# Extra first-part matmuls in the opening TensorE products of the first sequence

A Trainium2 kernel in raw Bass, reviewed for correctness before it was run.

## The reference

~~~python
import math
import jax, jax.numpy as jnp
from jax import lax
import numpy as np
D_MODEL = 1024
BATCH = 1
SEQ = 1024
DEPTH = 1
DEC_BATCH = 1
DEC_SEQ = 1024
PAST_LEN = 128
HEAD_DIM = 64
HEADS_PER_GROUP = 4
ATTN_PATTERNS = ((128, 1), (512, 4), (2048, 16))
N_ATTN_HEADS = HEADS_PER_GROUP * len(ATTN_PATTERNS)
ATTN_WIDTH = N_ATTN_HEADS * HEAD_DIM
ATTN_OUT_WIDTH = HEADS_PER_GROUP * HEAD_DIM
ROPE_DIM = HEAD_DIM // 4
ROPE_THETA = 500000.0
POOL_WINDOWS = (2, 4, 8, 16)
POOL_WIDTH = D_MODEL // 2
POOL_GROUP = POOL_WIDTH // len(POOL_WINDOWS)
IN_WIDTH = POOL_WIDTH + 3 * ATTN_WIDTH
D_FF = -(-8 * D_MODEL // (3 * 256)) * 256
BLOCK_Q = 64
NORM_EPS = 1e-6
kernel_name = "gated_pool_dilated_attn_encoder"
def rmsnorm(x, g):
    xf = x.astype(jnp.float32)
    y = xf * lax.rsqrt(jnp.mean(xf * xf, axis=-1, keepdims=True) + NORM_EPS) * g.astype(jnp.float32)
    return y.astype(x.dtype)
def partial_rope(t, pos):
    half = ROPE_DIM // 2
    inv = jnp.asarray(ROPE_THETA ** (-np.arange(half, dtype=np.float32) / half), dtype=jnp.float32)
    ang = pos[:, None] * inv[None, :]
    cos = jnp.cos(ang)[None, :, None, :]
    sin = jnp.sin(ang)[None, :, None, :]
    tf = t.astype(jnp.float32)
    x1 = tf[..., :half]
    x2 = tf[..., half:ROPE_DIM]
    rot = jnp.concatenate([x1 * cos - x2 * sin, x2 * cos + x1 * sin, tf[..., ROPE_DIM:]], axis=-1)
    return rot.astype(t.dtype)
def pool_mixer(u, maps, scale):
    B, S, _ = u.shape
    uf = u.astype(jnp.float32)
    c = jnp.pad(jnp.cumsum(uf, axis=1), ((0, 0), (1, 0), (0, 0)))
    pos = np.arange(S)
    outs = []
    for g, w in enumerate(POOL_WINDOWS):
        sl = slice(g * POOL_GROUP, (g + 1) * POOL_GROUP)
        lo = np.clip(pos - w // 2, 0, S)
        hi = np.clip(pos + w // 2, 0, S)
        cnt = jnp.asarray((hi - lo).astype(np.float32))[None, :, None]
        cg = c[..., sl]
        outs.append((cg[:, hi] - cg[:, lo]) / cnt - uf[..., sl])
    pooled = jnp.stack(outs, axis=2)
    mixed = jnp.einsum('bsgc,gcd->bsgd', pooled, maps.astype(jnp.float32)).reshape(B, S, POOL_WIDTH)
    return (mixed * scale.astype(jnp.float32)).astype(u.dtype)
def dilated_window_attention(q, k, v, window, dilation):
    B, S, H, E = q.shape
    d = dilation
    n = S // d
    R = (window // 2) // d
    qb = math.gcd(n, BLOCK_Q)
    nb = n // qb
    span = qb + 2 * R
    def to_sub(t):
        return t.reshape(B, n, d, H, E).transpose(0, 2, 1, 3, 4)
    qs = to_sub(q).reshape(B, d, nb, qb, H, E)
    pad = ((0, 0), (0, 0), (R, R), (0, 0), (0, 0))
    kp = jnp.pad(to_sub(k), pad)
    vp = jnp.pad(to_sub(v), pad)
    kidx = np.arange(nb)[:, None] * qb + np.arange(span)[None, :]
    kb = kp[:, :, kidx]
    vb = vp[:, :, kidx]
    s = jnp.einsum('bdnqhe,bdnkhe->bdnhqk', qs, kb, preferred_element_type=jnp.float32) * (E ** -0.5)
    rel = np.arange(span)[None, :] - R - np.arange(qb)[:, None]
    key_sub = kidx - R
    mask = (np.abs(rel) <= R)[None] & ((key_sub >= 0) & (key_sub < n))[:, None, :]
    s = jnp.where(jnp.asarray(mask)[None, None, :, None], s, -jnp.inf)
    m = jnp.max(s, axis=-1, keepdims=True)
    p = jnp.exp(s - m)
    den = jnp.sum(p, axis=-1, keepdims=True)
    o = jnp.einsum('bdnhqk,bdnkhe->bdnqhe', p, vb.astype(jnp.float32)) / den.transpose(0, 1, 2, 4, 3, 5)
    lse = (m + jnp.log(den))[..., 0].transpose(0, 1, 2, 4, 3)
    o = o.reshape(B, d, n, H, E).transpose(0, 2, 1, 3, 4).reshape(B, S, H, E)
    lse = lse.reshape(B, d, n, H).transpose(0, 2, 1, 3).reshape(B, S, H)
    return o, lse
def attention_branch(z_attn):
    B, S, _ = z_attn.shape
    q = z_attn[..., :ATTN_WIDTH].reshape(B, S, N_ATTN_HEADS, HEAD_DIM)
    k = z_attn[..., ATTN_WIDTH:2 * ATTN_WIDTH].reshape(B, S, N_ATTN_HEADS, HEAD_DIM)
    v = z_attn[..., 2 * ATTN_WIDTH:].reshape(B, S, N_ATTN_HEADS, HEAD_DIM)
    pos = jnp.arange(S, dtype=jnp.float32)
    q = partial_rope(q, pos)
    k = partial_rope(k, pos)
    outs, lses = [], []
    for g, (w, dil) in enumerate(ATTN_PATTERNS):
        hs = slice(g * HEADS_PER_GROUP, (g + 1) * HEADS_PER_GROUP)
        o, l = dilated_window_attention(q[:, :, hs], k[:, :, hs], v[:, :, hs], w, dil)
        outs.append(o)
        lses.append(l)
    outs = jnp.stack(outs, axis=0)
    alpha = jax.nn.softmax(jnp.stack(lses, axis=0), axis=0)
    merged = jnp.sum(alpha[..., None] * outs, axis=0).reshape(B, S, ATTN_OUT_WIDTH)
    return merged.astype(z_attn.dtype)
def encoder_forward(x, norm_mix, w_in, pool_maps, pool_scale, w_up_pool, w_up_attn, w_gate, b_gate,
                    w_out, norm_ffn, w_ffn_gate, w_ffn_up, w_ffn_down, norm_final):
    for l in range(DEPTH):
        h = rmsnorm(x, norm_mix[l])
        z = h @ w_in[l]
        a = pool_mixer(z[..., :POOL_WIDTH], pool_maps[l], pool_scale[l]) @ w_up_pool[l]
        b = attention_branch(z[..., POOL_WIDTH:]) @ w_up_attn[l]
        gates = jax.nn.sigmoid(h @ w_gate[l] + b_gate[l])
        g_a = gates[..., :D_MODEL]
        g_b = gates[..., D_MODEL:]
        x = x + (g_a * a + g_b * b) @ w_out[l]
        h = rmsnorm(x, norm_ffn[l])
        x = x + (jax.nn.silu(h @ w_ffn_gate[l]) * (h @ w_ffn_up[l])) @ w_ffn_down[l]
    return rmsnorm(x, norm_final)
def setup_inputs(seed: int = 0) -> dict:
    key = jax.random.key(seed)
    ks = jax.random.split(key, 18)
    f32 = jnp.float32
    def dense(k, shape, fan_in):
        return jax.random.normal(k, shape, f32) * (fan_in ** -0.5)
    def gain(k, shape):
        return 1.0 + 0.05 * jax.random.normal(k, shape, f32)
    return {
        "x_prompt": jax.random.normal(ks[0], (BATCH, SEQ, D_MODEL), f32),
        "x_sample": jax.random.normal(ks[1], (DEC_BATCH, DEC_SEQ, D_MODEL), f32),
        "norm_mix": gain(ks[2], (DEPTH, D_MODEL)),
        "w_in": dense(ks[3], (DEPTH, D_MODEL, IN_WIDTH), D_MODEL),
        "pool_maps": dense(ks[4], (DEPTH, len(POOL_WINDOWS), POOL_GROUP, POOL_GROUP), POOL_GROUP),
        "pool_scale": gain(ks[5], (DEPTH, POOL_WIDTH)),
        "w_up_pool": dense(ks[6], (DEPTH, POOL_WIDTH, D_MODEL), POOL_WIDTH),
        "w_up_attn": dense(ks[7], (DEPTH, ATTN_OUT_WIDTH, D_MODEL), ATTN_OUT_WIDTH),
        "w_gate": dense(ks[8], (DEPTH, D_MODEL, 2 * D_MODEL), D_MODEL),
        "b_gate": 0.02 * jax.random.normal(ks[9], (DEPTH, 2 * D_MODEL), f32),
        "w_out": dense(ks[10], (DEPTH, D_MODEL, D_MODEL), D_MODEL),
        "norm_ffn": gain(ks[11], (DEPTH, D_MODEL)),
        "w_ffn_gate": dense(ks[12], (DEPTH, D_MODEL, D_FF), D_MODEL),
        "w_ffn_up": dense(ks[13], (DEPTH, D_MODEL, D_FF), D_MODEL),
        "w_ffn_down": dense(ks[14], (DEPTH, D_FF, D_MODEL), D_FF),
        "norm_final": gain(ks[15], (D_MODEL,)),
    }
def reference(x_prompt, x_sample, norm_mix, w_in, pool_maps, pool_scale, w_up_pool, w_up_attn, w_gate, b_gate,
              w_out, norm_ffn, w_ffn_gate, w_ffn_up, w_ffn_down, norm_final):
    y_prompt = encoder_forward(x_prompt, norm_mix, w_in, pool_maps, pool_scale, w_up_pool, w_up_attn, w_gate,
                               b_gate, w_out, norm_ffn, w_ffn_gate, w_ffn_up, w_ffn_down, norm_final)
    y_sample = encoder_forward(x_sample, norm_mix, w_in, pool_maps, pool_scale, w_up_pool, w_up_attn, w_gate,
                               b_gate, w_out, norm_ffn, w_ffn_gate, w_ffn_up, w_ffn_down, norm_final)
    return (y_prompt, y_sample)
_drawn_inputs = setup_inputs
def setup_inputs(seed=0):
    import zlib
    import numpy as np
    out = dict(_drawn_inputs(seed))
    spreads = {}
    factors = {'b_gate': 8.0}
    for name, (base, spread) in spreads.items():
        noise = np.random.default_rng([zlib.crc32(name.encode()), seed]).standard_normal(out[name].shape)
        drawn = base * np.exp(spread * noise) if base else spread * noise
        out[name] = __import__('jax').numpy.asarray(drawn.astype(out[name].dtype))
    for name, factor in factors.items():
        out[name] = (out[name] * factor).astype(out[name].dtype)
    return out
~~~

## The kernel before

This version passed the check below.

Parts that the change does not touch are left out, as marked.

~~~python
from contextlib import ExitStack
import numpy as np
import concourse.bass as bass
from concourse import mybir
F32 = mybir.dt.float32
F32R = mybir.dt.float32r
ALU = mybir.AluOpType
ACT = mybir.ActivationFunctionType
AX_X = mybir.AxisListType.X
P = 128
SEQS, T, D = 2, 1024, 1024
KD = D // P
TT = T // P
H2 = 512
HEAD, HPG, GROUPS = 64, 4, 3
DIL = (1, 4, 16)
RADIUS = 64
AW = HEAD * HPG * GROUPS
PW = 512
POOL_GROUPS = 4
FF = 2816
FF_TILES = FF // P
EPS = 1e-6
ROPE_HALF, THETA = 8, 500000.0
UNITS = 2 * TT
N_UNITS = GROUPS * UNITS
BIG = 3.0e38
PRODUCTS = (("A11", 0, True), ("S2", 1, True), ("A12", 0, False), ("S3", 2, True), ("S1", 3, True),
            ("A22", 2, False), ("S4", 3, False))
PARTS = tuple(p[0] for p in PRODUCTS)
TR_ORDER = ("A11", "A12", "A22", "S1", "S2", "S3", "S4")
RESULTS = ((0, 0), (1, 1), (1, 0), (0, 1))
RING = 4
N_QK, N_VP = 6, GROUPS
SPILL0 = N_QK + N_VP
FF0 = SPILL0 + 2 + TT
N_SPILL = FF0 - SPILL0
FF_PAIRS = FF_TILES
N_PAIRS = FF0 + FF_PAIRS
FRONT = 7 * FF0
N_PROD = 7 * N_PAIRS
KC = FF_TILES // 2
DOWN = (("A11", 0, True, ((0, 0),)), ("S1", 1, True, ((1, 1),)), ("S2", 0, False, ((0, 1),)),
        ("S4", 1, False, ((0, 1),)), ("S3", 0, False, ((1, 0), (1, 1))), ("A12", 1, True, ((0, 0),)),
        ("A22", 0, True, ((1, 0),)))
OUT_ADDS = 2 * TT
ADDED_BY = [OUT_ADDS + 4 * sum(len(p[3]) for p in DOWN[:o]) for o in range(len(DOWN) + 1)]
N_OPS = N_PROD + KC * len(DOWN)
DOWN_LOADS = {0: (0, 0, 0), 1: (0, 1, 1), 2: (1, 1, 2), 5: (1, 0, 2)}
LOAD_N = {(o, k): n * KC + k for n, o in enumerate(DOWN_LOADS) for k in range(KC)}
PAIR_SUMS = 4 * N_PAIRS
FINAL = ((4, 6, 0, 2, 5, 7, 1, 3), (0, 2, 4, 6, 1, 3, 5, 7))
ATT0 = 7 * SPILL0 + 3
N_DUOS = N_UNITS // 2
N_QUADS = N_DUOS // 2
MASKED_DUOS = N_DUOS // GROUPS * 2
PAIR_BANKS = (6, 4)
POOL0, POOL_STEP = ATT0 + 6, 6
VT_AFTER = {7 * (N_QK + g) + (4, 6, 7, 8)[c]: (g, c) for g in range(GROUPS) for c in range(4)}
MERGE0 = ATT0 + N_UNITS + 4
SPREAD0 = MERGE0 + 5
SUM_AFTER = {SPREAD0 + 4 + (3 * i + 1) // 2: (i // 2, i % 2) for i in range(4)}
MERGE = [(q, h, g) for q in range(2) for h in range(2) for g in range(GROUPS)]
POOL_JOBS = [(e // 2, e % 2) for e in range(8)]
FOLD_TR = 14
FOLD_AFTER = {FOLD_TR + 2 + 4 * g: g for g in range(POOL_GROUPS)}
# ... lines 67 to 72 left out
UP_ORDER = [(0, 0), (1, 0), (0, 1), (1, 1)] + [(j, a) for j in range(2, TT) for a in range(2)]
UP_COUNT = {(j, a, h): 2 * n + h + 1 for n, (j, a) in enumerate(UP_ORDER) for h in range(2)}
OUT_ROUNDS = (((0, 1, 2), range(8)), ((3, 4, 5), range(7, -1, -1)), ((6, 7), range(8)))
VISITS, SLOT_OF, WO_ROW, WO_AFTER = [], [], [], []
# ... lines 77 to 90 left out
N_WO = len(SLOT_OF)
FIRST_VISITS = ((0, (0, 1)), (1, (0, 1)), (0, (2,)), (1, (2,)))
QUARTERS = ("A21", "A22", "A11", "A12")
FILLS = [(p, i) for p in range(3) for i in range(4)] + [(3, 2), (3, 0), (3, 1), (3, 3)]
# ... lines 95 to 97 left out
TR_BANK = [4 + f % 4 for f in range(28)]
PURE = ("A11", "A12", "A22")
SUM_PARTS = ("S2", "S3", "S1", "S4")
MADE = ("S1", "S2", "S3", "S4")
MADE_COUNT = {(part, p): (4 if p == 0 else 4 + 4 * p) + i + 1 for p in range(4) for i, part in enumerate(MADE)}
POOL_LOWS = [(part, p) for p in range(2) for part in SUM_PARTS] + [("S1", 2), ("S4", 2)]
DVE_LOWS = ([(part, 0) for part in PURE * 2] + [("A22", 1), ("A11", 1), ("A12", 1)]
            + [(part, 2) for part in ("A22", "A11", "S2", "A12")] + [("A11", 3), ("S3", 2)]
            + [(part, 3) for part in ("A12", "S2", "S3", "S1", "A22", "S4")])
POOL_COUNT = {low: n + 1 for n, low in enumerate(POOL_LOWS)}
DVE_COUNT = {low: n + 1 for n, low in enumerate(DVE_LOWS)}
ACT_HIS = ([(part, 0) for part in PURE * 2 + SUM_PARTS] + [(part, 1) for part in ("A22", "A11", "A12") + SUM_PARTS]
# ... lines 110 to 114 left out
OPENING = (0, 2, 7, 9, 1, 4, 3, 5, 6, 8, 10, 11, 12, 13)
PLACE = {m: k for k, m in enumerate(OPENING)}
IN_FRONT = 9
FIRST_PARTS = ([(part, p) for p in range(4) for part in ("A11", "A12")]
               + [("S2", 0), ("A22", 0), ("S2", 1), ("S2", 3), ("S2", 2)] + [("S1", p) for p in range(4)]
               + [("S3", p) for p in (0, 1, 3, 2)] + [("A22", p) for p in (1, 2, 3)] + [("S4", p) for p in range(4)])
FIRST_BANKS = (0, 1, 6, 2, 3, 4, 5, 7, 1, 2, 3, 4, 5, 7, 2, 3, 4, 7, 5, 4, 2, 7, 5, 4, 7, 5, 4, 7)
PARTS_AT = (FIRST_PARTS, [(part, p) for p in range(4) for part in TR_ORDER])
PART_AT = [{key: f for f, key in enumerate(parts)} for parts in PARTS_AT]
TILES_AT = [{key: n for n, key in enumerate(keys)} for keys in ([(p, e) for e in range(2) for p in range(4)],
# ... lines 125 to 136 left out
EARLY = {1: (0,)}
EARLY.update({k: tuple(range(3 * k - 5, 3 * k - 2)) for k in range(2, KC)})
STATS_AT = ((2, 10), (3, 2), (3, 6), (3, 9))
FINAL_AT = ((5, 6, 7, 8), (2, 3, 6, 7))
NORMS_AT = ((3, 0), (3, 1), (3, 4), (3, 6), (4, 4), (4, 8), (6, 3), (6, 4))
SUMS_AT = ((4, 1), (4, 4), (4, 7), (4, 10), (6, 4), (6, 5), (6, 6), (6, 7), (6, 8), (6, 8), (6, 9), (6, 10))
TAIL = 3
LEAD = 3
def slot_of(s, m):
    if m < FRONT:
        return (2, 3, 1, 0)[place(s, m) % RING]
    return RING if m == FRONT else (1, 0, 2, 3)[(m - FRONT - 1) % RING]
PER_SEQ = {
# ... lines 150 to 166 left out
DMA_SEMS = {"wraw_half": 2, "tab_in": 2, "godd_in": 1, "mask_in": 1, "gmix_in": 1, "gffn_in": 1, "gfin_in": 1,
# ... lines 168 to 182 left out
VA_DUE = (3, 3, 5, 5, 9, 9)
# ... lines 184 to 219 left out
def encoder(nc, x, w_in, maps, w_up_pool, w_up_attn, w_gate, w_out, w_fg, w_fu, w_fd,
# ... lines 221 to 223 left out
    with ctx:
        def sem(name):
            return ctx.enter_context(nc.semaphore(name))
# ... lines 227 to 229 left out
        SP_ = 28672
        S = at("S", 0, [4, 7, 2, 4, P], F32R)
        XR = 4 * SP_
        WR = XR + 32768
        WX = WR + 36864
        SR = WX + 20480
        EX = SR + 8192
        X = at("X", XR, [TT, D])
# ... lines 238 to 250 left out
        wraw_ff = [at(f"wraw_ff{r}", o, [8, 2, P]) for r, o in enumerate((WX + 8192, WX))]
        t_hi = [at(f"t_hi{r}", WR + 16384 + 4096 * r, [H2], F32R) for r in range(RING + 1)]
        t_lo = [at(f"t_lo{r}", WR + 18432 + 4096 * r, [H2], F32R) for r in range(RING + 1)]
        t_front = [at("t1", WR + 32768, [4, P]), at("t2", WR + 34816, [4, P])]
# ... lines 255 to 264 left out
        V = [at(f"V_att{r}", XR + 16384 + 4608 * r, [9, P]) for r in range(2)]
# ... lines 266 to 288 left out
        Y = at("Y", 0, [4, 7, D], F32R)
# ... lines 290 to 305 left out
        R = [[at(f"R{r}_{k}", o, [H2]) for k, o in enumerate(r_at[r])] for r in range(3)]
# ... lines 307 to 325 left out
        ps = ctx.enter_context(nc.psum_tensor("ps", [P, 8, H2], F32))
# ... lines 327 to 745 left out
        def _(pool):
# ... lines 747 to 777 left out
            def low_part(s, m, src):
                pool.wait_ge(thi_ready, due("thi_ready", s, place(s, m) + 1))
                r = slot_of(s, m)
                shape = (lambda a: a.rearrange("p (k c) -> p k c", c=P)) if len(src.shape) == 3 else (lambda a: a)
                nc.gpsimd.tensor_tensor(shape(t_lo[r][:, :]), src, shape(t_hi[r][:, :]).bitcast(F32), ALU.subtract
                                        ).then_inc(t_ready, 1)
                if m == SPREAD0 + 1:
# ... lines 785 to 895 left out
            for s in range(SEQS):
# ... lines 897 to 952 left out
                for m in range(N_PROD, N_OPS):
# ... lines 954 to 959 left out
                    if m == N_PROD + 3:
                        first_sums(s, i)
                        third_sum(s, i)
                        fourth_sum(s, i)
        @block.tensor
        def _(pe):
            pe.wait_ge(ident_in, 16)
# ... lines 967 to 971 left out
            def three(o_ps, w, r, begins, ends):
                nc.tensor.matmul(o_ps, w[0], r[0], start=begins, stop=False, skip_group_check=True)
                nc.tensor.matmul(o_ps, w[0], r[1], start=False, stop=False, skip_group_check=True)
                return nc.tensor.matmul(o_ps, w[1], r[0], start=False, stop=ends, skip_group_check=True)
            def part_transposes(s, fs):
                made = {"S1": 1, "S2": 2, "S3": 3, "S4": 4}
                for f in fs:
# ... lines 979 to 989 left out
                    for k in range(4):
                        tile = m[made[part] - 1][:, k, :] if part in made else src[part][:, k * P:(k + 1) * P]
                        ins = nc.tensor.transpose(ps[:, b, k * P:(k + 1) * P], tile, ident_sb[:, :])
                    ins.then_inc(tr_full, 1)
                    last[b] = ("s_ready", s, f + 1)
            def quarter_fills(s, fs):
                for f in fs:
# ... lines 997 to 1014 left out
                    for c, tile in enumerate(tiles):
                        ins = nc.tensor.transpose(ps[:, b, c * P:(c + 1) * P], tile, ident_sb[:, :])
                    ins.then_inc(fill_full, 1)
                    last[b] = reader
            def parts_ready(s, n, part, pairs):
                if n == 0:
                    pe.wait_ge(s_ready, due("s_ready", s, max(PART_AT[s][part, p] for p in range(pairs)) + 1))
                    return
                pe.wait_ge(pure_ready, due("pure_ready", s, max(DVE_COUNT.get((part, p), 0) for p in range(pairs))))
                if part in SUM_PARTS:
                    pe.wait_ge(low_ready, due("low_ready", s, max(POOL_COUNT.get((part, p), 0) for p in range(pairs))))
            def scores(s, duo):
                first = PAIR_BANKS[duo % 2]
                for unit in (2 * duo, 2 * duo + 1):
                    g, p, b = unit // UNITS, unit // TT, unit % TT
                    lo, wid, _, _ = window(g, b)
                    if b == 0:
                        pe.wait_ge(qa_in[p % 2], due(f"qa_in{p % 2}", s, p // 2 + 1))
                    if unit == 0:
                        pe.wait_ge(qk_ready, due("qk_ready", s, 24))
                    c = 256 * (unit % 2)
                    if g == 2:
                        for r in range(2):
                            for h in range(2):
                                if unit % 2 == 0 and r == 0:
                                    bank_read(first + h)
                                rows, block = slice(HEAD * h, HEAD * h + HEAD), slice(b * P + HEAD * r, b * P + HEAD * (r + 1))
                                ins = nc.tensor.matmul(ps[HEAD * r:HEAD * (r + 1), first + h, c:c + HEAD], qk[p % 2][rows, 0, block],
                                                       qk[p % 2][rows, 1, block], start=True, stop=True, skip_group_check=True)
                        continue
                    for h in range(2):
                        if unit % 2 == 0:
                            bank_read(first + h)
                        rows = slice(HEAD * h, HEAD * h + HEAD)
                        ins = nc.tensor.matmul(ps[:, first + h, c:c + wid], qk[p % 2][rows, 0, b * P:(b + 1) * P],
                                               qk[p % 2][rows, 1, lo:lo + wid], start=True, stop=True)
                ins.then_inc(s_full, 1)
                for h in range(2):
                    last[first + h] = ("p_ready", s, duo + 1)
            def prob_transposes(s, duo):
                pe.wait_ge(p_ready, due("p_ready", s, duo + 1))
                if duo == UNITS // 2 or duo == UNITS // 2 + 1:
                    pe.wait_ge(far_zero, due("far_zero", s, 2 * (duo - UNITS // 2) + 2))
                for unit in (2 * duo, 2 * duo + 1):
                    b = PAIR_BANKS[duo % 2] + unit % 2
                    bank_read(b)
                    n = 0
                    if unit // UNITS == 2:
                        ins = nc.tensor.transpose(ps[:, b, 0:P], prob[duo % 2][:, unit % 2, 0, 0:P], ident_sb[:, :])
                    for h in range(2 if unit // UNITS < 2 else 0):
                        for first, length in chunks(unit // UNITS, unit % TT):
                            ins = nc.tensor.transpose(ps[0:length, b, n * P:(n + 1) * P],
                                                      prob[duo % 2][:, unit % 2, h, first:first + length], ident_sb[:, :])
                            n += 1
                    last[b] = ("pt_ready", s, duo + 1)
                ins.then_inc(pt_full, 1)
            def prob_v(s, q):
                pe.wait_ge(pt_ready, due("pt_ready", s, 2 * q + 2))
                bank_read(5)
                g, p = 4 * q // UNITS, q // 2
                if q % 2 == 0:
                    pe.wait_ge(va_in[p % 2], due(f"va_in{p % 2}", s, VA_DUE[p]))
                for duo in (2 * q, 2 * q + 1):
                    pT, c0 = probT[duo % 2], 2 * P * (duo % 2)
                    if g == 2:
                        for u in range(2):
                            for r in range(2):
                                for h in range(2):
                                    rows, block = (slice(HEAD * a, HEAD * (a + 1)) for a in (h, r))
                                    at_c = c0 + u * P + HEAD * r
                                    ins = nc.tensor.matmul(ps[rows, 5, at_c:at_c + HEAD], V[p % 2][rows, (2 * duo + u) % TT, block],
                                                           pT[rows, u, 0, block], start=True, stop=True, skip_group_check=True)
                        continue
                    for us in ((slice(0, 2),) if g == 1 else (slice(0, 1), slice(1, 2))):
                        tiles = window(g, (2 * duo + us.start) % TT)[2]
                        for c, v in enumerate(tiles):
                            length = v_tokens(g)[v][1]
                            for h in range(2):
                                rows = slice(HEAD * h, HEAD * h + HEAD)
                                ins = nc.tensor.matmul(ps[rows, 5, c0 + us.start * P:c0 + us.stop * P],
                                                       V[p % 2][0:length, v, rows],
                                                       pT[0:length, us, h * len(tiles) + c, :], start=(c == 0),
                                                       stop=(c == len(tiles) - 1), skip_group_check=True)
                ins.then_inc(o_full, 1)
                last[5] = ("o_ready", s, q + 1)
            def value_transposes(s, g, c):
                b = 6 + (4 * g + c) % 2
                if c == 0:
                    pe.wait_ge(c11_copied, due("c11_copied", s, g + 1))
                else:
                    pe.wait_ge(sums_done, due("sums_done", s, 5 * (N_QK + g) + 2 + c))
                if s == 0 and g == 0:
                    pe.wait_ge(folded_ready, POOL_GROUPS)
                bank_read(b)
                for k in range(4):
                    ins = nc.tensor.transpose(ps[:, b, k * P:(k + 1) * P], vT[c][:, k * P:(k + 1) * P], ident_sb[:, :])
                ins.then_inc(vt_full, 1)
                last[b] = ("vst_ready", s, 4 * g + c + 1)
            def turn_maps():
                pe.wait_ge(maps_in, 16)
                bank_read(6)
                for g in range(POOL_GROUPS):
                    ins = nc.tensor.transpose(ps[:, 6, g * P:(g + 1) * P], maps_raw[:, g, :], ident_sb[:, :])
                ins.then_inc(maps_turned, 1)
            def fold_maps(g):
                pe.wait_ge(upp_in[g % 2], 16 * (g // 2 + 1))
                pe.wait_ge(mapsT_ready, 1)
                if g == 0:
                    bank_read(7)
                else:
                    pe.wait_ge(folded_ready, g)
                for h in range(2):
                    ins = nc.tensor.matmul(ps[:, 6 + h, :], mapsT[:, g, :], upp[g % 2][:, half(h)], start=True, stop=True)
                ins.then_inc(folded_full, 1)
            def coefficient_transposes(s):
                pe.wait_ge(coef_split, due("coef_split", s, 1))
                for h in range(2):
                    bank_read(4 + h)
                    for t in range(4):
                        ins = nc.tensor.transpose(ps[0:24, 4 + h, t * P:(t + 1) * P], coef[:, 4 * h + t, :].bitcast(F32),
                                                  ident_sb[:, :])
                    last[4 + h] = ("cT_ready", s, 1)
                ins.then_inc(cT_full, 1)
            def spread_coefficients(s, f):
                q, h, g = MERGE[f]
                b = 4 + (f + 2) % 4
                if f == 0:
                    pe.wait_ge(sel_ready, due("sel_ready", s, 1))
                    pe.wait_ge(cT_ready, due("cT_ready", s, 1))
                bank_read(b)
                nc.tensor.matmul(ps[:, b, :], sel[:, 2 * g + q, :, :].rearrange("r h e -> r (h e)"), coefT[:, half(h)],
                                 start=True, stop=True).then_inc(ct_full, 1)
                last[b] = ("ct_read", s, f + 1)
            def pair_product(s, m, done=1):
                n, o = divmod(m, 7)
                part, b, begins = PRODUCTS[o]
                bank = bank_of(s, n, b)
                q, step = quad_step(m)
                if step in (1, 2):
                    prob_transposes(s, 2 * q + step - 1)
                if step == 3:
                    prob_v(s, q)
                q, step = quad_step(m + 1)
                if step == 0:
                    scores(s, 2 * q)
                    scores(s, 2 * q + 1)
                pe.wait_ge(t_ready, due("t_ready", s, place(s, m) + 1))
                if n in (0, FF0):
                    parts_ready(s, n, part, 4)
                if begins:
                    bank_read(bank)
                elif b == 0:
                    pe.wait_ge(p1_copied, due("p1_copied", s, n + 1))
                else:
                    pe.wait_ge(sums_done, due("sums_done", s, 5 * n + b))
                ins = multiply(s, m, 0, 4, begins)
                if done:
                    ins.then_inc(prod_done, done)
            def multiply(s, m, p0, p1, begins):
                n, o = divmod(m, 7)
                r = slot_of(s, m)
                for k in range(4):
                    w = [t[r][:, k * P:(k + 1) * P] for t in (t_hi, t_lo)]
                    ins = three(ps[:, bank_of(s, n, PRODUCTS[o][1]), p0 * P:p1 * P], w,
                                [S[:, p0:p1, o, hl, k, :] for hl in range(2)], begins and k == 0, k == 3)
                return ins
            def parted_product(s, m):
                n, o = divmod(m, 7)
                part, b, _ = PRODUCTS[o]
                pe.wait_ge(t_ready, due("t_ready", s, place(s, m) + 1))
                pe.wait_ge(sums_done, due("sums_done", s, 5 * n + b))
                parts_ready(s, n, part, LEAD)
                multiply(s, m, 0, LEAD, False)
                parts_ready(s, n, part, 4)
                multiply(s, m, LEAD, 4, False).then_inc(prod_done, 1)
            def leading_product(s, n, o):
                part, b, _ = PRODUCTS[o]
                pe.wait_ge(t_ready, due("t_ready", s, place(s, 7 * n + o) + 1))
                parts_ready(s, n, part, LEAD)
                bank_read(bank0(n) + b)
                multiply(s, 7 * n + o, 0, LEAD, True)
            def leading_rest(s, n, o, done=1):
                part = PRODUCTS[o][0]
                parts_ready(s, n, part, 4)
                multiply(s, 7 * n + o, LEAD, 4, False).then_inc(prod_done, done)
            def front_products(s):
                if s == 0:
                    part_transposes(s, range(8))
                    leading_product(s, 0, 0)
                    leading_rest(s, 0, 0)
                    pair_product(s, 2)
                    pair_product(s, 7)
                    part_transposes(s, range(8, 11))
                    pair_product(s, 9)
                    part_transposes(s, range(11, 17))
                    pair_product(s, 1)
                    part_transposes(s, range(17, 21))
                    pair_product(s, 4)
                    part_transposes(s, range(21, 24))
                    pair_product(s, 3)
                    part_transposes(s, range(24, 27))
                    pair_product(s, 5)
                    part_transposes(s, range(27, 28))
                    parted_product(s, 6)
                    last[7] = ("qk_ready", s, 4)
                else:
                    for m in range(4):
                        pair_product(s, m)
            def ff_products(s):
                leading_product(s, FF0, 0)
                leading_product(s, FF0, 1)
                quarter_fills(s, range(12, 16))
                leading_rest(s, FF0, 0)
                leading_product(s, FF0, 3)
                pair_product(s, 7 * FF0 + 2, done=0)
                leading_rest(s, FF0, 1, done=2)
                leading_rest(s, FF0, 3)
            def pair_banks(s, n):
                for b in range(4):
                    if n < N_QK:
                        reader = ("rope_read", 4 * n + b + 1)
                    elif n < FF0:
                        reader = (("c11_copied", n - N_QK + 1), ("sums_done", 5 * n + 1), ("sums_done", 5 * n + 4),
                                  ("sums_done", 5 * n + 5))[b]
                    else:
                        i = (n - FF0) // 2
                        reader = (("ff_done" if (n - FF0) % 2 else "silu_done"), 4 * i + b + 1)
                    last[bank_of(s, n, b)] = (reader[0], s, reader[1])
            def up_products(s, j, a):
                pe.wait_ge(wu_ready, due("wu_ready", s, 2 * j + a + 1))
                r = j % 2
                first, rows = ((0, list(zip(mix_hi, mix_lo))), (4, list(zip(m_hi, m_lo))))[a]
                for h in range(2):
                    b = 4 * r + 2 * a + h
                    if j == 0 and a == 1:
                        pe.wait_ge(mT_ready, due("mT_ready", s, 2))
                    bank_read(b)
                    for k, hl in enumerate(rows):
                        if j == 0 and a == 0 and h == 0:
                            pe.wait_ge(mixed_ready, due("mixed_ready", s, k + 1))
                        w = [t[r][:, first + k, :] for t in (wu_hi, wu_lo)]
                        ins = three(ps[:, b, :], w, [x[:, half(h)] for x in hl], k == 0, k == len(rows) - 1)
                    ins.then_inc(up_full, 1)
                    last[b] = (("a_read", "b_read")[a], s, 2 * j + h + 1)
            def out_products(s, visit, tiles):
                rnd, k, op = VISITS[visit]
                v = visit % 8
                pe.wait_ge(wo_ready, due("wo_ready", s, op + 1))
                if rnd == 0:
                    pe.wait_ge(y_ready, due("y_ready", s, k + 1))
                r = SLOT_OF[op]
                for t in tiles:
                    for n in range(2):
                        b = 2 * OUT_ROUNDS[rnd][0].index(t) + n
                        if v == 0:
                            bank_read(b)
                        w = [Y[:, t // 2, 3 + 2 * (t % 2) + hl, k * P:(k + 1) * P] for hl in range(2)]
                        ins = three(ps[:, b, :], w, [a[r][:, half(n)] for a in (wo_hi, wo_lo)], v == 0, v == 7)
                        if v == 7:
                            ins.then_inc(out_full, 1)
                            last[b] = ("x_added", s, 2 * t + n + 1)
                if v < 7 and t == OUT_ROUNDS[rnd][0][-1]:
                    ins.then_inc(wo_used, 1)
            def down_products(s, m, ts=range(4)):
                o, k = divmod(m - N_PROD, KC)
                part, group, begins, _ = DOWN[o]
                pe.wait_ge(t_ready, due("t_ready", s, m + 1))
                pe.wait_ge(d_ready, due("d_ready", s, m - N_PROD + 1))
                slot, d = slot_of(s, m), (m - N_PROD) % 4
                for t in ts:
                    b = 4 * group + t
                    if k == 0:
                        bank_read(b)
                    y = [a[d][:, t * P:(t + 1) * P] for a in (d_hi, d_lo)]
                    ins = three(ps[:, b, :], y, (t_hi[slot][:, :], t_lo[slot][:, :]), begins and k == 0, k == KC - 1)
                    if t == 3:
                        ins.then_inc(prod_done, 1)
                    elif k == KC - 1:
                        ins.then_inc(down_full, 1)
                    if k == KC - 1:
                        last[b] = ("x_added", s, ADDED_BY[o + 1] - 4 + t + 1)
            for s in range(SEQS):
                front_products(s)
                for n in range(FF0):
                    for m in range(7 * n + (0 if n else 4), 7 * n + 7):
                        if s == 0 and place(s, m) < IN_FRONT:
                            continue
                        pair_product(s, m)
                        if m in VT_AFTER:
                            value_transposes(s, *VT_AFTER[m])
                        if s == 0 and m == FOLD_TR:
                            turn_maps()
                        if s == 0 and m in FOLD_AFTER:
                            fold_maps(FOLD_AFTER[m])
                        if m == SPREAD0 - 2:
                            coefficient_transposes(s)
                        if 0 <= m - SPREAD0 < len(MERGE) // 2:
                            spread_coefficients(s, 2 * (m - SPREAD0))
                            spread_coefficients(s, 2 * (m - SPREAD0) + 1)
                    pair_banks(s, n)
                for j, a in UP_ORDER:
                    up_products(s, j, a)
                for visit, tiles in FIRST_VISITS:
                    out_products(s, visit, tiles)
                for visit in range(2, len(VISITS) - 3):
                    out_products(s, visit, OUT_ROUNDS[visit // 8][0])
                    quarter_fills(s, N2_AFTER.get(visit, ()))
                for t in OUT_ROUNDS[-1][0]:
                    for visit in range(len(VISITS) - 3, len(VISITS)):
                        out_products(s, visit, (t,))
                        quarter_fills(s, N2_LAST[t, visit])
                ff_products(s)
                for n in range(FF0, N_PAIRS):
                    for m in range(7 * n + (4 if n == FF0 else 0), 7 * n + 7):
                        pair_product(s, m)
                    pair_banks(s, n)
                for m in range(N_PROD, N_OPS if s + 1 < SEQS else N_OPS - TAIL):
                    down_products(s, m)
                    o, k = divmod(m - N_PROD, KC)
                    if o == 6 and s + 1 < SEQS:
                        part_transposes(s + 1, EARLY.get(k, ()))
                if s + 1 == SEQS:
                    for t in range(4):
                        for m in range(N_OPS - TAIL, N_OPS):
                            down_products(s, m, (t,))
        @block.scalar
        def _(act):
            for dst, src in ((ident_sb[:, :], ident), (p_scale[:, :], pool_scale), (b_g[:, :], b_gate),
                             (edge_sb[:, :, :], edge)):
                act.dma_start(dst, src).then_inc(ident_in if src is ident else const_in, 16)
            act.wait_ge(eps_set, 1)
            nc.scalar.activation(root[:, :], eps[:, :], ACT.Sqrt)
            def blocks(a):
                return a.rearrange("p (k c) -> p k c", c=P)
            def stats(s, n, t, x_now, squares):
                nc.scalar.activation(squares[:, :], x_now, ACT.Square, accum_out=ss[:, t:t + 1]).then_inc(ss_ready, 1)
                act.wait_ge(ss_ready, due("ss_ready", s, n))
                nc.scalar.activation(std[:, t:t + 1], ss[:, t:t + 1], ACT.Sqrt,
                                     bias=eps[:, :], scale=1.0 / D).then_inc(std_ready, 1)
            def first_stats(s, p, es=range(2)):
                for e in es:
                    act.wait_ge((xl_in, xh_in)[e][p], due(f"x{'lh'[e]}_in{p}", s, 1))
                    t, n = slice(2 * p + e, 2 * p + e + 1), TILES_AT[s][p, e] + 1
                    nc.scalar.activation(squares1[s][:, :], xb[s][p][e][:, :], ACT.Square, accum_out=ssx[:, t]
                                         ).then_inc(ssx_ready, 1)
                    act.wait_ge(ssx_ready, due("ssx_ready", s, n))
                    nc.scalar.activation(stdx[:, t], ssx[:, t], ACT.Sqrt, bias=eps[:, :], scale=1.0 / D
                                         ).then_inc(stdx_ready, 1)
            def second_stats(s, t):
                act.wait_ge(x_added, due("x_added", s, 2 * t + 2))
                if t == 7:
                    act.wait_ge(fill_full, due("fill_full", s, 8))
                stats(s, t + 1, t, X[:, t, :], squares2 if t < 7 else squares2_last)
            def part_his(s, fs):
                for f in fs:
                    part, p = PARTS_AT[s][f]
                    if s and f == 0:
                        act.wait_ge(t_made, due("t_made", s, 0))
                        act.wait_ge(t_ready, due("t_ready", s - 1, N_PROD + 6 * KC))
                    act.wait_ge(tr_full, due("tr_full", s, f + 1))
                    nc.scalar.copy(S[:, p, PARTS.index(part), 0, :, :], blocks(ps[:, tr_bank(s, f), :])
                                   ).then_inc(shi_ready, 1)
            def quarter_his(s, p, j=0, parts=PURE):
                for part in parts:
                    quarter, ks, n = quarter_at(p, part, j)
                    act.wait_ge(fill_full, due("fill_full", s, n))
                    nc.scalar.copy(S[:, p, PARTS.index(part), 0, ks, :], quarter).then_inc(hi2_ready, 1)
            def copy_a21(s, p, j=0):
                quarter, ks, n = quarter_at(p, "A21", j)
                act.wait_ge(fill_full, due("fill_full", s, n))
                if p > 1:
# ... lines 1386 to 1394 left out
            def operand_hi(s, m):
                if s or place(s, m) >= RING:
                    act.wait_ge(prod_done, due("prod_done", s, place(s, m) - RING + 1))
                dst = t_hi[slot_of(s, m)][:, :]
                if m >= N_PROD:
                    o, k = divmod(m - N_PROD, KC)
# ... lines 1401 to 1748 left out
        def _(dve):
            nc.vector.memset(eps[:, :], EPS).then_inc(eps_set, 1)
            chain = Chain(dve, dve_chain)
            V_ = nc.vector
# ... lines 1753 to 2038 left out
            def out_low(s, op):
# ... lines 2040 to 2042 left out
                V_.tensor_tensor(wo_lo[r][:, :], wo_raw[op % 3][:, :], wo_hi[r][:, :].bitcast(F32), ALU.subtract
                                 ).then_inc(wo_ready, 1)
            def times(s, n, c):
                h, j = RESULTS[c]
                i = (n - FF0) // 2
# ... lines 2048 to 2097 left out
            for s in range(SEQS):
# ... lines 2099 to 2220 left out
                for n in range(FF0, N_PAIRS):
                    for o in range(7):
# ... lines 2223 to 2225 left out
                        if (n - FF0) % 2 and o in (2, 4, 5, 6):
                            times(s, n, (2, 4, 5, 6).index(o))
                for m in range(N_PROD, N_OPS):
                    o, k = divmod(m - N_PROD, KC)
# ... lines 2230 to 2278 left out
WEIGHTS = ("w_in", "pool_maps", "w_up_pool", "w_up_attn", "w_gate", "w_out", "w_ffn_gate", "w_ffn_up",
           "w_ffn_down", "norm_mix", "norm_ffn", "norm_final", "pool_scale", "b_gate")
COLUMNS = ("pool_scale", "b_gate")
def kernel(**inputs):
# ... lines 2283 to 2292 left out
    args = [nc.dram_tensor(n, a.shape, F32, kind="ExternalInput").ap() for n, a in arrays.items()]
    consts = [nc.inline_tensor(c, n).ap() for c, n in zip(constants(), ("rope", "masks", "ident", "edge"))]
    o_rows = nc.dram_tensor("o_rows", (2 * GROUPS, P, T), F32, kind="Internal").ap()
    st_rows = nc.dram_tensor("st_rows", (T, 2 * GROUPS, 4), F32, kind="Internal").ap()
    qk_rows = nc.dram_tensor("qk_rows", (N_QK, P, 2, T), F32, kind="Internal").ap()
    v_rows = nc.dram_tensor("v_rows", (GROUPS, T, HPG * HEAD), F32, kind="Internal").ap()
    sp_rows = nc.dram_tensor("sp_rows", (2 * N_SPILL, P, T), F32, kind="Internal").ap()
    mix_rows = nc.dram_tensor("mix_rows", (POOL_GROUPS, P, T), F32, kind="Internal").ap()
    up_rows = nc.dram_tensor("up_rows", (P, POOL_GROUPS, D), F32, kind="Internal").ap()
    d_rows = nc.dram_tensor("d_rows", (7, KC, P, H2), F32, kind="Internal").ap()
    out = nc.dram_tensor("out", (SEQS, T, D), F32, kind="ExternalOutput").ap()
# ... lines 2304 to 2308 left out
~~~

## The change

The opening of the first sequence leaves TensorE idle twice: while the last token quarter of A11 is being split, and between the first product and the next one. The change adds `repeat_first`, which issues a few matmuls on operands that are already loaded and sends the results to PSUM bank 6, which is free at that point. Eight go between the two pieces of the first product and four after it. TensorE thus stays busy, so that its clock gate opens earlier, and the results are thrown away.

~~~diff
--- before.py
+++ after.py
@@ -1196,13 +1196,19 @@
             def leading_rest(s, n, o, done=1):
                 part = PRODUCTS[o][0]
                 parts_ready(s, n, part, 4)
                 multiply(s, 7 * n + o, LEAD, 4, False).then_inc(prod_done, done)
+            def repeat_first(times):
+                for _ in range(times):
+                    nc.tensor.matmul(ps[:, 6, 0:LEAD * P], t_hi[slot_of(0, 0)][:, 0:P], S[:, 0:LEAD, 0, 0, 0, :],
+                                     start=True, stop=True, skip_group_check=True)
             def front_products(s):
                 if s == 0:
                     part_transposes(s, range(8))
                     leading_product(s, 0, 0)
+                    repeat_first(8)
                     leading_rest(s, 0, 0)
+                    repeat_first(4)
                     pair_product(s, 2)
                     pair_product(s, 7)
                     part_transposes(s, range(8, 11))
                     pair_product(s, 9)
~~~

## The check

The check is the build for the chip, then a run in the instruction-level simulator with its race detector on. The run must end, and the outputs must be finite and agree with the reference within bounds. The ways it can end:

A. it passes
B. a data race: two accesses to the same memory (SBUF, PSUM or DRAM) that nothing orders, a PSUM bank conflict among them
C. a semaphore race: a wait that different increments can meet, or an increment or clear that is not ordered with a wait and can change what the wait sees
D. deadlock or hang: instructions wait on each other for ever, whether the build finds the cycle, the simulator stops, or the run times out
E. NaN or inf turns up in an output or on the way
F. wrong values: finite, but they differ from the reference by more than the check allows
G. a read of memory that was never written or still holds another tile's data, or an access out of bounds
H. the build refuses the kernel: no space, an operand or instruction that the hardware rules do not allow, or a check of the builder such as low-precision accumulation
I. the chip stops the program with an error

## The review, before the run

**Shapes and dtypes.** The output is `ps[:, 6, 0:LEAD * P]`, 384 columns of one bank. The weights are `t_hi[...][:, 0:P]` and the moving operand is `S[:, 0:LEAD, 0, 0, 0, :]`. These are the slices `multiply(s, 0, 0, LEAD, ...)` uses for k = 0 and the high half. They are legal and already written.

**Bank 6, earlier readers.** `FIRST_BANKS` puts transpose f = 2, (A11, 1), in bank 6, and `last[6]` becomes `("s_ready", s, 3)`. `leading_product` has called `parts_ready(s, 0, "A11", 3)`. The A11 parts of p = 0, 1, 2 sit at f = 0, 2, 4, so the wait is `s_ready` ≥ 5. That covers the readers of f = 2, so there is no bank conflict.

**Bank 6, later users.** No later transpose in `FIRST_BANKS` names bank 0 or bank 6. Bank 4 is still in use at f = 26, so pair 1's first product, `pair_product(s, 7)`, almost certainly owns bank 6. It starts with `start=True` over all 512 columns, on the same in-order engine, and readers wait for its `prod_done`. The discarded values reach nobody. The open group of product 0 is in bank 0, so its written-bits are untouched.

**Semaphores.** The repeats neither wait nor increment, so all counts keep their values. No new deadlock or semaphore race follows.

**S.** The A11 high part is read by later products too and is rewritten only much later. This is safe.

**t_hi, first call.** `slot_of(0, 0)` is `(2, 3, 1, 0)[0]`, so the repeats read `t_hi[2]`. The write is covered by `t_ready` ≥ 1 in `leading_product`. The eight repeats precede the last matmul of `leading_rest`, which carries `.then_inc(prod_done, 1)`. TensorE completes matmuls in order, as the Trainium skill's TensorE page states, so `prod_done` = 1 covers these eight reads.

**t_hi, second call.** The four repeats come after that increment and still read `t_hi[2]`. `prod_done` is what releases the slot: `operand_hi` runs `act.wait_ge(prod_done, due("prod_done", s, place(s, m) - RING + 1))`. `OPENING` is (0, 2, 7, 9, 1, ...), so m = 1 has place 4 and waits for `prod_done` ≥ 1. Its destination is `t_hi[slot_of(0, 1)]`, with 4 % 4 = 0, so `t_hi[2]` again. ScalarE may write the slot as soon as product 0 has signalled, while the four repeats are still reading it. The next TensorE increment that would cover them is `prod_done` = 2 from `pair_product(s, 2)`, and this wait does not ask for it.

An earlier ScalarE wait on a later TensorE signal could save it, such as `tr_full` ≥ 9 in `part_his` for f = 8. TensorE issues that transpose after product 7. The ScalarE order of these calls is not shown. Parts from f = 8 on start with S2 and A22, two products away. The operand of place 4 can be made as soon as product 0 ends, so issuing it before `part_his` of f = 8 is the natural schedule.

**Timing.** Four matmuls of 384 columns take about 0.64 µs at 2.4 GHz and twice that at 1.2 GHz. This is comparable to one ScalarE pass over 512 columns, so a real overlap is possible. A detector that goes by ordering needs no overlap.

**Numerics.** Even if the slot changes under the repeats, only discarded columns of bank 6 differ. Wrong values or NaN in the output are unlikely.

The place that deserves least trust is `repeat_first(4)` after `leading_rest`: it reads a ring slot after the increment that hands the slot back.

Chances: A 0.29, B 0.62, C 0.02, D 0.01, E 0.01, F 0.02, G 0.01, H 0.02, I 0.00.

Forecast: B

## The result

The version failed with a data race.

~~~text
RaceCondition: Single-core race (core 0)
WRITE(t_hi2_109) without proper synchronization with prior op READ(t_hi2_109) which is PE instruction #68, but this WRITE is only synchronized with PE instructions through #64.
Prior Instruction I-4906 :  PE Matmult out=[dt.float32@ps_set+3072:[[4096, 128], [1, 384]]] in=[dt.float32r@S_49_set:[[28672, 128], [7168, 3], [1, 128]], dt.float32r@t_hi2_109_set:[[512, 128], [1, 128]]] start_tensor_calc=True stop_tensor_calc=True tile_size=(128, 128) tile_position=(0, 0) 
Current Instruction I-18862 : ACT TensorCopy wait:S[t_made]>=2 out=[dt.float32r@t_hi2_109_set:[[512, 128], [1, 512]]] in=[dt.float32@t2_118_set:[[512, 128], [1, 512]]]  update:S[thi_ready]++1
~~~

## The repair

A later version passed the same check. Against the failing version:

~~~diff
--- before.py
+++ after.py
@@ -1201,19 +1201,18 @@
                 for _ in range(times):
                     nc.tensor.matmul(ps[:, 6, 0:LEAD * P], t_hi[slot_of(0, 0)][:, 0:P], S[:, 0:LEAD, 0, 0, 0, :],
                                      start=True, stop=True, skip_group_check=True)
             def front_products(s):
                 if s == 0:
                     part_transposes(s, range(8))
                     leading_product(s, 0, 0)
                     repeat_first(8)
                     leading_rest(s, 0, 0)
-                    repeat_first(4)
                     pair_product(s, 2)
                     pair_product(s, 7)
                     part_transposes(s, range(8, 11))
                     pair_product(s, 9)
                     part_transposes(s, range(11, 17))
                     pair_product(s, 1)
                     part_transposes(s, range(17, 21))
                     pair_product(s, 4)
                     part_transposes(s, range(21, 24))
~~~

## Why

**The fault.** `leading_rest(s, 0, 0)` ends with `multiply(s, 7 * n + o, LEAD, 4, False).then_inc(prod_done, done)`. That increment hands back the operand slot of product 0. The next line, `repeat_first(4)`, reads the same slot through `t_hi[slot_of(0, 0)][:, 0:P]`. No increment that ScalarE waits for before its next write of the slot covers those reads.

**The slot.** `OPENING` begins (0, 2, 7, 9, 1). Product 0 has place 0 and product 1 has place 4. `(2, 3, 1, 0)[place(s, m) % RING]` with `RING = 4` gives slot 2 for both, so the shared buffer is `t_hi[2]`, the `t_hi2` of the message. `operand_hi` waits with `due("prod_done", s, place(s, m) - RING + 1)`. For place 4 the count is 4 - 4 + 1 = 1, the increment of product 0. A write for place 8 would ask for 5, so the writer in the message fits place 4.

**The instruction numbers.** Before the second call, TensorE issues:
- `part_transposes(s, range(8))`: 8 × 4 = 32 transposes.
- `leading_product(s, 0, 0)`: 4 × 3 = 12 matmuls.
- `repeat_first(8)`: 8 matmuls.
- `leading_rest(s, 0, 0)`: 4 × 3 = 12 matmuls.

The sum is 64. Counted from 1, #64 is the last matmul of `leading_rest`, which carries the increment. The four repeats are #65 to #68. The message names #68 as the reader and says that the write is ordered only through #64, which agrees exactly. The operands agree too: 3072 is 6 × 512, so the output lies in bank 6, and 384 columns are `LEAD * P`.

**The order of events.** TensorE finishes product 0 and raises `prod_done` to 1. ScalarE then meets its count and may copy `t2` into all 512 columns of `t_hi[2]`. The copy's printed wait, `t_made` ≥ 2, does not put it after the repeats, and the tool finds no other ordering. TensorE may still be reading the slot for the four repeats. Its next increment, `prod_done` = 2 from `pair_product(s, 2)`, would cover them, but the write does not need that value.

**The repair.** It deletes the single line `repeat_first(4)`. This removes the late reads, so it cures the race and does not merely hide it. The helper and `repeat_first(8)` stay, and that version passed. The eight matmuls read the same slot and write the same bank, but stand before the matmul with the increment. In-order TensorE completion lets `prod_done` = 1 cover them. The helper's operands, its use of bank 6 and its eight-fold use are therefore not by themselves the cause.

Four repeats could probably be kept by leaving the increment off the last matmul of `leading_rest` in this call and putting it on the last repeat; both helpers would need a small change, since `leading_rest` always calls `then_inc` and `repeat_first` returns no instruction. That is not run, and it would delay every waiter for product 0.

**What is not settled.** The message reports a single finding, so the failing run does not show whether the four repeats had a second fault. The lines that make the ScalarE copy's call order are left out. The tie to place 4 rests on the ring arithmetic and the #64 in the message.

## On a chip

The unordered access is real on a chip as well: the Trainium skill's architecture overview states that engines run in parallel and that unsynchronised access to the same memory is a hazard. The repeats could then multiply with a mixture of old and new weights, but they write only bank 6, and wrong output values would follow only if a reader took them before a `start=True` product overwrote them. The code shown suggests that none does, although `bank_of` is left out, so harm to the outputs is not shown.

## The review in hindsight

The review named the fault and the letter. The deciding step was to treat the two calls separately and ask on which side of `.then_inc(prod_done, 1)` each one stands: "The four repeats come after that increment and still read `t_hi[2]`." It then worked out that place 4 returns to slot 2 and waits for `prod_done` ≥ 1 only. The tool's "#64" and "#68" confirm that arithmetic.

It also named one thing that could have rescued the change, an earlier ScalarE wait on a later TensorE signal such as `tr_full` ≥ 9, and left it open because those lines are out. The message closes it: the write was ordered only through #64.

One weak spot does not affect the forecast. The estimate of "about 0.64 µs at 2.4 GHz" assumes one column per cycle for these float32r operands, which nothing shown supports. The review's own remark that the detector goes by ordering made the estimate unnecessary.

## What to carry to other kernels

When instructions are added that read a ring buffer, find the increment that gives that buffer back and check that every added read is certain to have completed when that increment fires. Extra work whose result is thrown away still reads its operands, and those reads need the same ordering as useful ones. When one helper is called in several places, check each call against the release: here the eight matmuls before it passed and the four after it raced.
